# Memory-sequence RMS norm moved to PE column sums against a ones vector, and its preparation interleaved earlier into the attention fill

A Trainium2 kernel in Tile, reviewed for correctness before it was run.

## The reference

~~~python
import math
import jax, jax.numpy as jnp
from jax import lax
import numpy as np
D_MODEL = 1024
BATCH = 1
SEQ = 1024
DEPTH = 2
N_MEM = 256
A_HEADS = 4
A_QK_DIM = 64
A_V_DIM = 2 * A_QK_DIM
A_QK_COLS = A_HEADS * 2 * A_QK_DIM
A_WIDTH = A_HEADS * A_V_DIM
POOL_WINDOWS = (2, 4, 8, 16)
POOL_GROUPS = len(POOL_WINDOWS)
POOL_GROUP_DIM = (D_MODEL // 2) // POOL_GROUPS
POOL_WIDTH = POOL_GROUPS * POOL_GROUP_DIM
EVEN_IN = 2 * A_QK_COLS + A_WIDTH + POOL_WIDTH
EVEN_MIX = A_WIDTH + POOL_WIDTH
CONV_WIDTH = 3
CONV_DIM = D_MODEL
X_HEADS = 4
X_HEAD_DIM = D_MODEL // X_HEADS
D_FF = 4 * D_MODEL
REL_BUCKETS = 32
REL_MAX_EXACT = REL_BUCKETS // 2
REL_MAX_DIST = 128
Q_BLOCK = 128
N_EVEN = (DEPTH + 1) // 2
N_ODD = DEPTH // 2
EPS = 1e-6
kernel_name = "hybrid_diffattn_pool_shortconv_trunk"
def rms_norm(x, g):
    xf = x.astype(jnp.float32)
    y = xf * lax.rsqrt(jnp.mean(xf * xf, axis=-1, keepdims=True) + EPS)
    return (y * g.astype(jnp.float32)).astype(x.dtype)
def t5_bucket(n):
    small = n < REL_MAX_EXACT
    nf = jnp.maximum(n, 1).astype(jnp.float32)
    large = REL_MAX_EXACT + (jnp.log(nf / REL_MAX_EXACT)
                             / math.log(REL_MAX_DIST / REL_MAX_EXACT)
                             * (REL_BUCKETS - REL_MAX_EXACT)).astype(jnp.int32)
    large = jnp.minimum(large, REL_BUCKETS - 1)
    return jnp.where(small, n, large)
def diff_attention(q1, q2, k1, k2, v, lam, bias_dist):
    B, S = q1.shape[0], q1.shape[1]
    nb = S // Q_BLOCK
    scale = A_QK_DIM ** -0.5
    qb1 = q1.reshape(B, nb, Q_BLOCK, A_HEADS, A_QK_DIM).transpose(1, 0, 2, 3, 4)
    qb2 = q2.reshape(B, nb, Q_BLOCK, A_HEADS, A_QK_DIM).transpose(1, 0, 2, 3, 4)
    starts = jnp.arange(nb, dtype=jnp.int32) * Q_BLOCK
    kpos = jnp.arange(S, dtype=jnp.int32)
    def block(args):
        qa, qc, start = args
        qpos = start + jnp.arange(Q_BLOCK, dtype=jnp.int32)
        dist = qpos[:, None] - kpos[None, :]
        causal = dist >= 0
        bias = bias_dist[:, jnp.clip(dist, 0, S - 1)]
        def probs(q, k):
            s = jnp.einsum('bqhd,bkhd->bhqk', q, k).astype(jnp.float32) * scale + bias
            s = jnp.where(causal, s, -jnp.inf)
            return jax.nn.softmax(s, axis=-1)
        a = probs(qa, k1) - lam * probs(qc, k2)
        return jnp.einsum('bhqk,bkhd->bqhd', a.astype(v.dtype), v)
    out = lax.map(block, (qb1, qb2, starts))
    return out.transpose(1, 0, 2, 3, 4).reshape(B, S, A_HEADS, A_V_DIM)
def multi_scale_pool(u, pool_w, pool_scale):
    B, S = u.shape[0], u.shape[1]
    ug = u.reshape(B, S, POOL_GROUPS, POOL_GROUP_DIM).astype(jnp.float32)
    c = jnp.concatenate([jnp.zeros((B, 1, POOL_GROUPS, POOL_GROUP_DIM), jnp.float32),
                         jnp.cumsum(ug, axis=1)], axis=1)
    t = jnp.arange(S, dtype=jnp.int32)
    pooled = []
    for gi, w in enumerate(POOL_WINDOWS):
        cg = c[:, :, gi]
        cp = jnp.concatenate([jnp.zeros((B, w - 1, POOL_GROUP_DIM), jnp.float32), cg], axis=1)
        win_sum = cg[:, 1:] - cp[:, :S]
        count = jnp.minimum(t + 1, w).astype(jnp.float32)[None, :, None]
        pooled.append(win_sum / count - ug[:, :, gi])
    p = jnp.stack(pooled, axis=2).astype(u.dtype)
    y = jnp.einsum('bsgc,gcd->bsgd', p, pool_w) * pool_scale.reshape(POOL_GROUPS, POOL_GROUP_DIM)
    return y.reshape(B, S, POOL_WIDTH)
def even_mixer(h, w_in, w_out, lq1, lk1, lq2, lk2, subln_g, pool_w, pool_scale,
               bias_dist, lambda_init):
    B, S = h.shape[0], h.shape[1]
    proj = h @ w_in
    q = proj[..., :A_QK_COLS].reshape(B, S, A_HEADS, 2, A_QK_DIM)
    k = proj[..., A_QK_COLS:2 * A_QK_COLS].reshape(B, S, A_HEADS, 2, A_QK_DIM)
    v = proj[..., 2 * A_QK_COLS:2 * A_QK_COLS + A_WIDTH].reshape(B, S, A_HEADS, A_V_DIM)
    u = proj[..., 2 * A_QK_COLS + A_WIDTH:]
    lam = (jnp.exp(jnp.sum(lq1.astype(jnp.float32) * lk1.astype(jnp.float32)))
           - jnp.exp(jnp.sum(lq2.astype(jnp.float32) * lk2.astype(jnp.float32)))
           + lambda_init)
    o = diff_attention(q[..., 0, :], q[..., 1, :], k[..., 0, :], k[..., 1, :], v, lam, bias_dist)
    o = (rms_norm(o, subln_g) * (1.0 - lambda_init)).reshape(B, S, A_WIDTH)
    y = multi_scale_pool(u, pool_w, pool_scale)
    return jnp.concatenate([o, y], axis=-1) @ w_out
def odd_mixer(h, w_in, conv_w, w_out):
    S = h.shape[1]
    proj = h @ w_in
    b_gate = proj[..., :CONV_DIM]
    c_gate = proj[..., CONV_DIM:2 * CONV_DIM]
    z = c_gate * proj[..., 2 * CONV_DIM:]
    zp = jnp.pad(z, ((0, 0), (CONV_WIDTH - 1, 0), (0, 0)))
    y = zp[:, 0:S] * conv_w[0]
    for tap in range(1, CONV_WIDTH):
        y = y + zp[:, tap:tap + S] * conv_w[tap]
    return (b_gate * y) @ w_out
def cross_attention(h, mem_n, wq, wkv, wo):
    B, S = h.shape[0], h.shape[1]
    M = mem_n.shape[1]
    q = (h @ wq).reshape(B, S, X_HEADS, X_HEAD_DIM)
    kv = (mem_n @ wkv).reshape(B, M, 2, X_HEADS, X_HEAD_DIM)
    s = jnp.einsum('bshd,bmhd->bhsm', q, kv[:, :, 0]).astype(jnp.float32) * X_HEAD_DIM ** -0.5
    p = jax.nn.softmax(s, axis=-1)
    o = jnp.einsum('bhsm,bmhd->bshd', p.astype(h.dtype), kv[:, :, 1]).reshape(B, S, D_MODEL)
    return o @ wo
def sq_relu_mlp(h, w1, w2):
    a = jax.nn.relu(h @ w1)
    return (a * a) @ w2
def setup_inputs(seed: int = 0) -> dict:
    key = jax.random.key(seed)
    ks = iter(jax.random.split(key, 32))
    f32 = jnp.float32
    def nrm(shape, scale):
        return jax.random.normal(next(ks), shape, f32) * scale
    def gain(shape):
        return 1.0 + nrm(shape, 0.02)
    return {
        "x": nrm((BATCH, SEQ, D_MODEL), 1.0),
        "mem": nrm((BATCH, N_MEM, D_MODEL), 1.0),
        "rel_bias": nrm((REL_BUCKETS, A_HEADS), 0.5),
        "mem_norm_g": gain((D_MODEL,)),
        "norm_mix_g": gain((DEPTH, D_MODEL)),
        "norm_xattn_g": gain((DEPTH, D_MODEL)),
        "norm_mlp_g": gain((DEPTH, D_MODEL)),
        "final_norm_g": gain((D_MODEL,)),
        "ab_w_in": nrm((N_EVEN, D_MODEL, EVEN_IN), D_MODEL ** -0.5),
        "ab_w_out": nrm((N_EVEN, EVEN_MIX, D_MODEL), EVEN_MIX ** -0.5),
        "lambda_q1": nrm((N_EVEN, A_QK_DIM), 0.1),
        "lambda_k1": nrm((N_EVEN, A_QK_DIM), 0.1),
        "lambda_q2": nrm((N_EVEN, A_QK_DIM), 0.1),
        "lambda_k2": nrm((N_EVEN, A_QK_DIM), 0.1),
        "subln_g": gain((N_EVEN, A_V_DIM)),
        "pool_w": nrm((N_EVEN, POOL_GROUPS, POOL_GROUP_DIM, POOL_GROUP_DIM), POOL_GROUP_DIM ** -0.5),
        "pool_scale": 1.0 + nrm((N_EVEN, POOL_WIDTH), 0.1),
        "conv_w_in": nrm((N_ODD, D_MODEL, 3 * CONV_DIM), D_MODEL ** -0.5),
        "conv_w": nrm((N_ODD, CONV_WIDTH, CONV_DIM), CONV_WIDTH ** -0.5),
        "conv_w_out": nrm((N_ODD, CONV_DIM, D_MODEL), CONV_DIM ** -0.5),
        "xattn_wq": nrm((DEPTH, D_MODEL, D_MODEL), D_MODEL ** -0.5),
        "xattn_wkv": nrm((DEPTH, D_MODEL, 2 * D_MODEL), D_MODEL ** -0.5),
        "xattn_wo": nrm((DEPTH, D_MODEL, D_MODEL), D_MODEL ** -0.5),
        "mlp_w1": nrm((DEPTH, D_MODEL, D_FF), D_MODEL ** -0.5),
        "mlp_w2": nrm((DEPTH, D_FF, D_MODEL), D_FF ** -0.5),
    }
def reference(x, mem, rel_bias, mem_norm_g, norm_mix_g, norm_xattn_g, norm_mlp_g,
              final_norm_g, ab_w_in, ab_w_out, lambda_q1, lambda_k1, lambda_q2,
              lambda_k2, subln_g, pool_w, pool_scale, conv_w_in, conv_w, conv_w_out,
              xattn_wq, xattn_wkv, xattn_wo, mlp_w1, mlp_w2):
    S = x.shape[1]
    buckets = t5_bucket(jnp.arange(S, dtype=jnp.int32))
    bias_dist = rel_bias.astype(jnp.float32)[buckets].T
    mem_n = rms_norm(mem, mem_norm_g)
    h = x
    for l in range(DEPTH):
        i = l // 2
        hn = rms_norm(h, norm_mix_g[l])
        if l % 2 == 0:
            lambda_init = 0.8 - 0.6 * math.exp(-0.3 * l)
            h = h + even_mixer(hn, ab_w_in[i], ab_w_out[i], lambda_q1[i], lambda_k1[i],
                               lambda_q2[i], lambda_k2[i], subln_g[i], pool_w[i],
                               pool_scale[i], bias_dist, lambda_init)
        else:
            h = h + odd_mixer(hn, conv_w_in[i], conv_w[i], conv_w_out[i])
        h = h + cross_attention(rms_norm(h, norm_xattn_g[l]), mem_n,
                                xattn_wq[l], xattn_wkv[l], xattn_wo[l])
        h = h + sq_relu_mlp(rms_norm(h, norm_mlp_g[l]), mlp_w1[l], mlp_w2[l])
    return rms_norm(h, final_norm_g)
_drawn_inputs = setup_inputs
def setup_inputs(seed=0):
    import zlib
    import numpy as np
    out = dict(_drawn_inputs(seed))
    spreads = {}
    factors = {'mem_norm_g': 8.0,
     'norm_xattn_g': 8.0,
     'final_norm_g': 8.275,
     'lambda_q1': 8.0,
     'subln_g': 4.846,
     'norm_mlp_g': 2.817}
    for name, (base, spread) in spreads.items():
        noise = np.random.default_rng([zlib.crc32(name.encode()), seed]).standard_normal(out[name].shape)
        drawn = base * np.exp(spread * noise) if base else spread * noise
        out[name] = __import__('jax').numpy.asarray(drawn.astype(out[name].dtype))
    for name, factor in factors.items():
        out[name] = (out[name] * factor).astype(out[name].dtype)
    return out
~~~

## The kernel before

This version passed the check below.

Parts that the change does not touch are left out, as marked.

~~~python
import math
from contextlib import ExitStack
import numpy as np
import concourse.bass as bass
import concourse.tile as tile
from concourse import mybir
from concourse._compat import with_exitstack
from concourse.masks import make_identity
F32 = mybir.dt.float32
F32R = mybir.dt.float32r
AF = mybir.ActivationFunctionType
ALU = mybir.AluOpType
AX = mybir.AxisListType
P = 128
D = 1024
S = 1024
KT = D // P
M = 256
H = 512
EPS = 1e-6
NEG = -1.0e30
LAMBDA_INIT = 0.8 - 0.6 * math.exp(0.0)
NSLOT = 44
WR = 4
RATE = 1.9
YGAP = 6
GROUPS = (3, 2, 1, 0)
IN_ORDER = {mybir.EngineType.PE, mybir.EngineType.Activation, mybir.EngineType.DVE}
G_MIX, G_X, G_MLP, G_FIN, G_MEM = (0, 8), (16, 24), (32, 40), 48, 56
C_CONV, C_PSC, C_SUB = 64, 88, 92
NVEC = 93
@with_exitstack
def hybrid_trunk(ctx: ExitStack, tc: tile.TileContext, xT, memT, vecs, lams, rel, onehot, negrow, invcnt,
                 w_qk0, w_in, w_out, pool_w, conv_in, conv_out, wq, wkv, wo, w1, w2, out):
    nc = tc.nc
    cp = ctx.enter_context(tc.tile_pool(name="cp", bufs=1))
    sb = ctx.enter_context(tc.tile_pool(name="sb", bufs=1))
    small = ctx.enter_context(tc.tile_pool(name="small", bufs=8))
    pp = ctx.enter_context(tc.tile_pool(name="pp", bufs=2, space=bass.MemoryType.PSUM))
    dp = ctx.enter_context(tc.tile_pool(name="dp", bufs=1, space=bass.MemoryType.DRAM))
    def slot(name, dt=F32, shape=(P, S)):
        return sb.tile(list(shape), dt, tag="A", bufs=NSLOT, name=name)
    def pair(name, shape=(P, S)):
        return slot(f"{name}h", F32R, shape), slot(f"{name}l", F32R, shape)
    def psg(name, shape=(P, S)):
        return pp.tile(list(shape), F32, tag="g", bufs=2, name=name)
    def psb(name, shape=(P, H), tag="b"):
        return pp.tile(list(shape), F32, tag=tag, bufs=2, name=name)
    def f32(t):
        return t.bitcast(F32)
    def half(h):
        return slice(h * H, (h + 1) * H)
    def cut(hi, lo, src, scale=None):
        if scale is None:
            nc.scalar.activation(hi, src, AF.Copy)
            nc.vector.tensor_sub(lo, src, f32(hi))
        else:
            nc.scalar.activation(hi, src, AF.Copy, scale=scale)
            nc.vector.scalar_tensor_tensor(lo, src, scale, f32(hi), op0=ALU.mult, op1=ALU.subtract)
    FLAT = (P, KT, P)
    order = [(FLAT, w_in[8])]
    for h in range(1, 4):
        order.append((FLAT, w_in[12 + GROUPS[h - 1]]))
        order += [(FLAT, w_in[4 * i + h]) for i in range(3)]
    order.append((FLAT, w_in[12 + GROUPS[3]]))
    for l in range(2):
        order += [((P, 2, H), wkv[l, c, kp]) for c in range(4) for kp in range(4)]
    order += [(FLAT, w_out[n]) for n in range(KT)]
    for l in range(2):
        if l == 1:
            for j in range(KT):
                order += [(FLAT, conv_in[i * KT + j]) for i in (1, 2, 0)]
# ... lines 73 to 80 left out
    def w_load():
        while state["loaded"] < len(order):
# ... lines 83 to 87 left out
            for i, src in enumerate(srcs):
                raw = sb.tile(list(shape), F32, tag="wr", bufs=WR, name=f"wr{u}_{i}")
                nc.sync.dma_start(raw, src)
                raws[u].append(raw)
            state["held"] += len(srcs)
            state["loaded"] += 1
    def w_cut():
# ... lines 95 to 99 left out
        hi = sb.tile(shape, F32R, tag="wh", bufs=2, name=f"wh{u}_{g}")
        lo = sb.tile(shape, F32R, tag="wl", bufs=2, name=f"wl{u}_{g}")
        done = False
        if len(raw) == 1:
            cut(hi, lo, raw[0])
            done = True
        else:
            a, b = raw[0], raw[1]
            if g == 0 and u in tails:
                t = sb.tile(shape, F32, tag="wt", bufs=1, name=f"wt{u}")
                raw.append(t)
                nc.vector.tensor_add(t[:, 4:], b[:, :4], b[:, 4:])
                nc.vector.tensor_sub(t[:, :4], b[:, :4], a[:, :4])
# ... lines 113 to 115 left out
            elif u in tails:
                if g < 3:
                    cut(hi, lo, raw[g])
                else:
                    cut(hi[:, :4], lo[:, :4], a[:, 4:])
                    done = True
            elif g == 0:
                t = sb.tile(shape, F32, tag="wt", bufs=1, name=f"wt{u}")
                raw.append(t)
                nc.vector.tensor_add(t[:, 4:], b[:, :4], b[:, 4:])
                nc.vector.tensor_sub(t[:, :4], a[:, :4], t[:, 4:])
# ... lines 127 to 133 left out
            else:
                cut(hi[:, :4], lo[:, :4], b[:, 4:])
                done = True
        cuts.append((hi, lo))
        state["group"] += 1
        if done:
# ... lines 140 to 143 left out
    def w_next():
        while len(cuts) < state["used"] + 2 and state["unit"] < len(order):
            w_cut()
        state["used"] += 1
# ... lines 148 to 161 left out
    def steps(outs, w, act, k, ks=KT):
        hi, lo = w
        for wt, i in ((hi, 0), (hi, 1), (lo, 0)):
            for h, ps in outs:
                nc.tensor.matmul(ps, wt[:, k, :], act.part(k, i, h),
                                 start=(k == 0 and wt is hi and i == 0), stop=(k == ks - 1 and wt is lo))
    def gemm(act, name, hooks=None):
        w = w_next()
        ps = psg(name)
        for k in range(KT):
            if hooks and k in hooks:
                hooks[k]()
            steps([(h, ps[:, half(h)]) for h in range(2)], w, act, k)
        return ps
    def gemm_halves(act, name, evac):
        w = w_next()
        for h in range(2):
            ps = psb(f"{name}_{h}", tag="f")
            for k in range(KT):
                steps([(h, ps)], w, act, k)
                yield
            evac(ps, h)
    SPLIT = ((0, 0, 0, True), (0, 1, 1, True), (1, 0, 0, False), (1, 1, 2, True), (2, 0, 0, False), (2, 1, 2, False),
             (3, 0, 0, False))
    ADDS = ([(0, 0)], [(0, 0)], [(0, 1)], [(1, 1)], [(1, 1)], [(0, 1)], [(1, 0)])
    TAIL = ((0, 0, 0, True), (0, 1, 1, True), (1, 0, 0, False), (3, 0, 1, True), (2, 0, 0, False), (1, 1, 2, True),
            (2, 1, 0, True))
    TAIL_ADDS = ([(0, 0)], [(0, 0)], [(0, 1)], [(1, 0)], [(1, 0), (1, 1)], [(1, 1), (0, 1)], [(0, 1)])
    class Split:
# ... lines 191 to 208 left out
    def split_gemm(act, name, evac, hooks=None, first=False, tail=False):
        x, yz = psb(f"{name}_x", tag="f"), psg(f"{name}_yz")
        banks = x, yz[:, :H], yz[:, H:]
        ws, seen = [], set()
        nk = KT // 2
        def steps_of(i, ks):
            g, s, b, new = (TAIL if tail else SPLIT)[i]
            w = ws[i // 2]
            for j in ks:
                for n, (a, c) in enumerate(((0, 0), (0, 1), (1, 0))):
                    nc.tensor.matmul(banks[b], w[a][:, 4 * (i % 2) + j, :], act.part(g, s, j, c),
                                     start=(new and j == 0 and n == 0), stop=(j == nk - 1 and n == 2),
                                     skip_group_check=True)
        def out(i):
            with tc.high_priority():
                for n, h in (TAIL_ADDS if tail else ADDS)[i]:
                    evac(n, h, banks[(TAIL if tail else SPLIT)[i][2]], (n, h) not in seen)
                    seen.add((n, h))
        for i in range(7):
            if i % 2 == 0:
                ws.append(w_next())
            for fn in (hooks or {}).get(i, ()):
                fn()
            if first and i < 4:
                if i % 2 == 1:
                    early, late = ((0, 1), (0, 1)) if i == 1 else ((3, 2), (2, 3))
# ... lines 235 to 237 left out
                        steps_of(q, range(nk - 1, nk))
                        out(q)
            else:
                steps_of(i, range(nk))
                out(i)
    def merged(*hooks):
        return {i: [f for h in hooks for f in h.get(i, ())] for i in range(7)}
    class Norm:
        def __init__(self, name, d=D):
            self.name, self.d, self.acc, self.rps = name, d, {}, {}
            self.ms = small.tile([P, KT], F32, tag="ms", name=f"{name}_ms")
            self.rcol = small.tile([P, KT], F32, tag="rcol", name=f"{name}_rcol")
            self.rbc = None
        def add(self, src, h=None):
            cs = slice(0, S) if h is None else half(h)
            if None not in self.acc:
                self.acc[None] = slot(f"{self.name}_acc")
                nc.scalar.activation(self.acc[None], src, AF.Square)
            else:
                acc, sq = self.acc[None], slot(f"{self.name}_sq")
                nc.scalar.activation(sq[:, cs], src, AF.Square)
                nc.vector.tensor_add(acc[:, cs], acc[:, cs], sq[:, cs])
        def stage1(self, halves=(0, 1)):
            for h in halves:
                acc = self.acc[None]
                ps = psb(f"{self.name}_n{h}", (P, 4, P))
                for i in range(4):
                    c = (4 * h + i) * P
                    nc.tensor.transpose(ps[:, i, :], acc[:, c : c + P], ident)
                nc.vector.tensor_reduce(self.ms[:, 4 * h : 4 * h + 4], ps, axis=AX.X, op=ALU.add)
            cs = slice(4 * halves[0], 4 * halves[-1] + 4)
            nc.vector.tensor_scalar(self.ms[:, cs], self.ms[:, cs], 1.0 / self.d, EPS, op0=ALU.mult, op1=ALU.add)
            nc.gpsimd.tensor_tensor(self.rcol[:, cs], self.ms[:, cs], mhalf[:, cs], op=ALU.pow)
        def stage2(self, halves=(0, 1)):
            if self.rbc is None:
                self.rbc = slot(f"{self.name}_rbc")
            for h in halves:
                ps = psb(f"{self.name}_b{h}", (P, 4, P))
                for i in range(4):
                    j = 4 * h + i
                    nc.tensor.transpose(ps[:, i, :], self.rcol[:, j : j + 1].to_broadcast([P, P]), ident)
                self.rps[h] = ps.rearrange("p a b -> p (a b)")
                nc.scalar.activation(self.rbc[:, half(h)], self.rps[h], AF.Copy)
    ident = cp.tile([P, P], F32, name="ident")
    make_identity(nc, ident)
    mhalf = cp.tile([P, KT], F32, name="mhalf")
    nc.gpsimd.memset(mhalf, -0.5)
    vec = cp.tile([P, NVEC], F32, name="vec")
    warm = cp.tile([P, KT], F32, name="warm")
    nc.scalar.activation(warm, mhalf, AF.Exp)
    def col(c):
        return vec[:, c : c + 1]
    toep = cp.tile([P, 4, 256], F32, name="toep")
    def bias_tile(h):
        bps = psb(f"bps{h}")
        brow = slot(f"brow{h}")
        nc.tensor.matmul(bps[:, :384], relt[:, h : h + 1].to_broadcast([P, P]), oneh[:, :384],
                         start=True, stop=True)
        nc.vector.tensor_add(brow[:, :384], bps[:, :384], oneh[:, 512:896])
        scr = dp.tile([P, 383], F32, name=f"scr{h}")
        nc.sync.dma_start(scr, brow[:, :383])
        sv = scr[:]
        nc.sync.dma_start(toep[:, h, :],
                          bass.AP(tensor=sv.tensor, offset=sv.offset + 127, ap=[[382, P], [1, 256]]))
    X = Act()
    n0 = Norm("n0")
    qk_ps = [psg("q0ps"), psg("k0ps")]
    xs = [slot(f"x{k}") for k in range(KT)]
    w0 = [slot(f"w0_{i}", F32, (P, 4, 256)) for i in range(2)]
    w0p = [pair(f"w0p{i}", (P, 4, 256)) for i in range(2)]
    relt = cp.tile([P, 4], F32, name="relt")
    oneh = slot("oneh")
    lt = cp.tile([P, 4, 64], F32, name="lt")
    icnt = cp.tile([P, 4, 16], F32, name="icnt")
    for k in range(KT):
        nc.sync.dma_start(w0[k // 4][:, k % 4, :], w_qk0[k])
        if k == 0:
            nc.sync.dma_start(vec, vecs)
            for h in range(2):
                nc.sync.dma_start(xs[k][:, half(h)], xT[k][:, half(h)])
        else:
            nc.sync.dma_start(xs[k], xT[k])
        if k == 4:
            nc.sync.dma_start(relt, rel)
            nc.sync.dma_start(oneh[:, :384], onehot)
            nc.sync.dma_start(oneh[:, 512:896], negrow.to_broadcast([P, 384]))
            nc.sync.dma_start(lt, lams.to_broadcast([P, 4, 64]))
    w_load()
    nc.sync.dma_start(icnt, invcnt.to_broadcast([P, 4, 16]))
    ps_raw = slot("ps_raw", F32, (P, 4, P))
    nc.sync.dma_start(ps_raw, pool_w)
    first = tc.manual_schedule(engines=IN_ORDER)
    first.__enter__()
    for k in range(KT):
# ... lines 332 to 334 left out
        for cs in ([half(0), half(1)] if k == 0 else [slice(0, S)]):
            cut(X.t[k][0][:, cs], X.t[k][1][:, cs], xs[k][:, cs], col(G_MIX[0] + k))
        n0.add(xs[k])
        for j in range(2):
            for a, i in ((0, 0), (0, 1), (1, 0)):
                for h in range(2):
                    nc.tensor.matmul(qk_ps[j][:, half(h)], wk[a][:, j * P : (j + 1) * P], X.part(k, i, h),
                                     start=(k == 0 and a == 0 and i == 0), stop=(k == KT - 1 and a > 0))
        if k >= KT - 2:
            w_cut()
    lp = cp.tile([P, 2, 64], F32, name="lp")
    nc.vector.tensor_mul(lp, lt[:, 0:4:2, :], lt[:, 1:4:2, :])
    ls = cp.tile([P, 2], F32, name="ls")
    nc.vector.tensor_reduce(ls, lp, axis=AX.X, op=ALU.add)
    nc.scalar.activation(ls, ls, AF.Exp)
    nlam = cp.tile([P, 1], F32, name="nlam")
    nc.vector.tensor_sub(nlam, ls[:, 1:2], ls[:, 0:1])
    nc.vector.tensor_scalar_add(nlam, nlam, -LAMBDA_INIT)
    sub_g = cp.tile([P, 1], F32, name="sub_g")
    nc.vector.tensor_scalar_mul(sub_g, col(C_SUB), 1.0 - LAMBDA_INIT)
    def scaled_half(ps, h, scale):
        t = slot("e")[:, :H]
        if scale:
            nc.vector.scalar_tensor_tensor(t, ps, scale, n0.rbc[:, half(h)], op0=ALU.mult, op1=ALU.mult)
        else:
            nc.vector.tensor_mul(t, ps, n0.rbc[:, half(h)])
# ... lines 361 to 363 left out
    def q_evac(t2, scale):
        return lambda ps, h: cut_half(t2, h, scaled_half(ps, h, scale))
    def v_evac(t2):
        def run(ps, h):
            t = scaled_half(ps, h, None)
            ps2 = psb("vt", (P, 4, P))
            for i in range(4):
                nc.tensor.transpose(ps2[:, i, :], t[:, i * P : (i + 1) * P], ident)
            cut(t2[0][:, 4 * h : 4 * h + 4, :], t2[1][:, 4 * h : 4 * h + 4, :], ps2)
        return run
# ... lines 374 to 378 left out
    def fill_v0():
        n0.stage1()
        ready, scaled = [], []
        v0 = gemm_halves(X, "v0", lambda ps, h: ready.append((ps, h)))
        for i, _ in enumerate(v0):
            if 1 <= i < 5:
                bias_tile(i - 1)
            if i == 7:
                n0.stage2()
        for h in range(2):
            for j in range(2):
                scaled.append((qkv[0][j], h, scaled_half(qk_ps[j][:, half(h)], h, 0.125 if j == 0 else None)))
                if len(scaled) == 2:
                    cut_half(*scaled.pop(0))
        cut_half(*scaled.pop(0))
        for e in ready:
            v_evac(qkv[0][2])(*e)
    def fill_qkv(h):
        qkv[h] = heads(h)
        for i, ev in enumerate(evacs(qkv[h])):
            yield from gemm_halves(X, f"qkv{h}_{i}", ev)
    fill_v0()
    first.__exit__(None, None, None)
    pw = pair("pw", (P, 4, P))
    cut(*pw, ps_raw)
    y_t, wait = {}, []
    def soon(n, fn):
        wait.append([n, fn])
    def tock():
        for e in list(wait):
# ... lines 409 to 412 left out
    def fill_u(g):
# ... lines 414 to 416 left out
        def ev(ps, h):
            nc.vector.tensor_mul(u[:, half(h)], ps, n0.rbc[:, half(h)])
        yield from gemm_halves(X, nm, ev)
        cur = {0: u}
        pc = {}
# ... lines 422 to 427 left out
        def window():
            c, pl = cur[g + 1], slot(f"{nm}_p")
            nc.vector.tensor_mul(c[:, : w - 1], c[:, : w - 1], icnt[:, g, : w - 1])
            nc.vector.scalar_tensor_tensor(pl, c, 1.0 / w, u, op0=ALU.mult, op1=ALU.subtract)
            pc[0], pc[1] = pair(f"{nm}_p")
            cut(pc[0], pc[1], pl)
            soon(8, tail)
        def tail():
            y = slot(f"y{g}")
            y_t[g] = y
            for h in range(2):
                ps2 = psb(f"{nm}_ps2_{h}")
                for n, (a, b) in enumerate(((0, 0), (0, 1), (1, 0))):
                    nc.tensor.matmul(ps2, pw[a][:, g, :], pc[b][:, half(h)], start=(n == 0), stop=(n == 2))
                nc.scalar.activation(y[:, half(h)], ps2, AF.Copy, scale=col(C_PSC + g))
        for lvl in range(g + 1):
            soon(4 + 6 * lvl, lambda lvl=lvl: level(lvl))
        soon(4 + 6 * (g + 1), window)
    o_t = {}
    def attention():
        units = [(h, qi) for h in range(4) for qi in range(KT)]
        st = {}
        def qk(u):
            h, qi = units[u]
            q, k, _ = qkv[h]
            L = (qi + 1) * P
            nm = f"s{h}_{qi}"
            st[u] = dict(negm=small.tile([P, 2], F32, tag="negm", name=f"{nm}_negm"),
                         den=small.tile([P, 2], F32, tag="den", name=f"{nm}_den"),
# ... lines 457 to 461 left out
            while c0 < L:
                c1 = c0 + min(max(L - c0, 256), 512)
                for n, (a, b) in enumerate(((0, 0), (0, 1), (1, 0))):
                    for m in range(2):
                        rows = slice(64 * m, 64 * m + 64)
                        nc.tensor.matmul(ps[m][:, c0:c1], q[a][rows, qi * P : (qi + 1) * P], k[b][rows, c0:c1],
                                         start=(n == 0), stop=(n == 2))
                c0 = c1
        def soft(u, m):
            h, qi = units[u]
            L = (qi + 1) * P
# ... lines 473 to 475 left out
            nc.vector.tensor_add(ps[:, lo_c:L], ps[:, lo_c:L], toep[:, h, 256 - (L - lo_c) :])
            nc.vector.tensor_reduce(s["negm"][:, m : m + 1], ps[:, :L], axis=AX.X, op=ALU.max, negate=True)
            nc.scalar.activation(s["pr"][m][:, :L], ps[:, :L], AF.Exp, bias=s["negm"][:, m : m + 1],
                                 accum_out=s["den"][:, m : m + 1])
        def mix(u):
            h, qi = units[u]
            L = (qi + 1) * P
            s = st[u]
            pr = s["pr"]
            rden = small.tile([P, 2], F32, tag="rden", name=f"rden{u}")
# ... lines 486 to 488 left out
            nc.vector.scalar_tensor_tensor(pr[0][:, :L], pr[1][:, :L], rden[:, 1:2], pr[0][:, :L],
                                           op0=ALU.mult, op1=ALU.add)
        at = {}
        def turn(u):
# ... lines 493 to 498 left out
            for g in range(len(a)):
                n = min(4, qi + 1 - 4 * g)
                if n <= 0:
                    continue
                tp = psb(f"tp{u}_{g}", (P, 4, P))
                for i in range(n):
                    ki = 4 * g + i
                    nc.tensor.transpose(tp[:, i, :], st[u]["pr"][0][:, ki * P : (ki + 1) * P], ident)
                cut(a[g][0][:, :n, cs], a[g][1][:, :n, cs], tp[:, :n, :])
            if j == 0:
                kz = qi + 1
                for i in range(2):
                    nc.gpsimd.memset(f32(a[kz // 4][i][:, kz % 4, cs]), 0.0)
            del st[u]
        def pv(h, p):
            if p == 0:
                o_t[h] = slot(f"o{h}")
            a, v = at.pop((h, p)), qkv[h][2]
            po = psb(f"po{h}_{p}")
            last = 2 * p + 1
            for ki in range(last + 1):
                for n, (i, j) in enumerate(((0, 0), (0, 1), (1, 0))):
                    nc.tensor.matmul(po[:, :256], v[i][:, ki, :], a[ki // 4][j][:, ki % 4, :],
                                     start=(ki == 0 and n == 0), stop=(ki == last and n == 2))
            nc.scalar.activation(o_t[h][:, p * 256 : (p + 1) * 256], po[:, :256], AF.Copy)
        pend = []
        def later(n, fn):
            pend.append([n, fn])
        def tick():
            for e in list(pend):
# ... lines 529 to 532 left out
        def sub_ln(h):
            sn = Norm(f"sub{h}", P)
            sn.add(o_t[h])
            def fin():
                sn.stage2()
                nc.vector.scalar_tensor_tensor(o_t[h], o_t[h], sub_g, sn.rbc, op0=ALU.mult, op1=ALU.mult)
            def mid():
                sn.stage1()
                later(2, fin)
            later(1, mid)
        def pv_last(h):
            pv(h, 3)
            sub_ln(h)
        def cost(u):
            return 1.0 + 5.0 * (units[u][1] + 1) / KT
        qk(0)
        yield 0, cost(0) / 3
        soft(0, 0)
        soft(0, 1)
        yield 0, cost(0) / 3
        for u in range(len(units)):
            h, qi = units[u]
            nx = u + 1 < len(units)
            yield u, cost(u) / 3
            if nx:
                qk(u + 1)
            mix(u)
            tick()
            yield u, cost(u) / 3
            if nx:
                soft(u + 1, 0)
            turn(u)
            if nx:
                soft(u + 1, 1)
            if qi % 2 == 1:
                later(1, (lambda h=h: pv_last(h)) if qi == 7 else (lambda h=h, p=qi // 2: pv(h, p)))
            yield u, cost(u) / 3
        while pend:
            yield len(units), 2.0
            tick()
    mem = {}
    def mem_load():
        mem["raw"] = [slot(f"mem{i}", F32, (P, 4, M)) for i in range(2)]
        for i in range(2):
            nc.sync.dma_start(mem["raw"][i], memT[i])
    def mem_parts():
        mh = mem["raw"]
        acc = slot("macc", F32, (P, 2, M))
        x = [pair(f"mem{i}", (P, 4, M)) for i in range(2)]
        mem["x"] = [x[0][0], x[1][0]], [x[0][1], x[1][1]]
        def squares(i):
            msq = slot(f"msq{i}", F32, (P, 4, M))
            nc.scalar.activation(msq, mh[i], AF.Square)
            nc.vector.tensor_reduce(acc[:, i, :], msq.rearrange("p k m -> p m k"), axis=AX.X, op=ALU.add)
        def parts(k):
            i, kk = k // 4, k % 4
            cut(x[i][0][:, kk, :], x[i][1][:, kk, :], mh[i][:, kk, :], col(G_MEM + k))
        def rms():
            nc.vector.tensor_add(acc[:, 0, :], acc[:, 0, :], acc[:, 1, :])
            ps = psb("mnps", (P, 4, P))
            for i in range(2):
                nc.tensor.transpose(ps[:, i, :], acc[:, 0, i * P : (i + 1) * P], ident)
            ms = small.tile([P, KT], F32, tag="ms", name="mms")
            nc.vector.tensor_reduce(ms[:, :2], ps[:, :2, :], axis=AX.X, op=ALU.add)
            nc.vector.tensor_scalar(ms[:, :2], ms[:, :2], 1.0 / D, EPS, op0=ALU.mult, op1=ALU.add)
            mem["r"] = cp.tile([P, 2], F32, name="rm")
            nc.gpsimd.tensor_tensor(mem["r"], ms[:, :2], mhalf[:, :2], op=ALU.pow)
        for k in range(KT):
            soon(4 + k, lambda k=k: parts(k))
        for i in range(2):
            soon(13 + 2 * i, lambda i=i: squares(i))
        soon(18, rms)
    kvd = {}
    def fill_kv(l):
        pend = []
        for c in range(4):
            nm = f"kv{l}_{c}"
            ps = [psb(f"{nm}_ps{mt}", tag="f") for mt in range(2)]
            for kp in range(4):
                w = w_next()
                for kk in range(2):
                    k = 2 * kp + kk
                    for mt in range(2):
                        for n, (i, j) in enumerate(((0, 0), (0, 1), (1, 0))):
                            nc.tensor.matmul(ps[mt], mem["x"][i][k // 4][:, k % 4, mt * P : (mt + 1) * P],
                                             w[j][:, kk, :],
                                             start=(k == 0 and n == 0), stop=(k == KT - 1 and n == 2))
                        yield
                if kp == 0:
                    for fn in pend:
                        fn()
                    pend = []
            d = dp.tile([P, S], F32, name=f"{nm}_d")
            kvd[l, c] = d
            t = slot(f"{nm}_t", F32, (P, 2, H))
            for mt in range(2):
                nc.scalar.activation(t[:, mt, :], ps[mt], AF.Copy, scale=mem["r"][:, mt : mt + 1])
            if c < 2:
                def fin(nm=nm, t=t, d=d):
                    t2 = slot(f"{nm}_t2", F32, (P, 4, M))
                    for jj in range(2):
                        tp = psb(f"{nm}_tp{jj}", (P, 2, M))
                        for j in range(2):
                            for mt in range(2):
                                nc.tensor.transpose(tp[:, j, mt * P : (mt + 1) * P],
                                                    t[:, mt, (2 * jj + j) * P : (2 * jj + j + 1) * P], ident)
                        nc.scalar.activation(t2[:, 2 * jj : 2 * jj + 2, :], tp, AF.Copy)
                    nc.scalar.dma_start(d, t2.rearrange("p a b -> p (a b)"))
                pend.append(fin)
            else:
                nc.scalar.dma_start(d, t.rearrange("p a b -> p (a b)"))
    def chain():
        for h in range(1, 4):
            yield from fill_u(GROUPS[h - 1])
            if h == 3:
                mem_load()
            yield from fill_qkv(h)
        mem_parts()
        yield from fill_u(GROUPS[3])
        yield from fill_kv(0)
    fill = chain()
    done = 0
    def run_fill(n):
        nonlocal done
        for _ in range(n):
            if next(fill, "end") == "end":
                return False
            tock()
            done += 1
        return True
    per_head = 4 * 2 * KT
    credit = 0.0
    for u, w in attention():
        if u % KT == KT - 1 and u // KT < 3:
            run_fill(max(0, (u // KT + 1) * per_head - done))
        credit += w * RATE
        n = int(credit)
        credit -= n
        run_fill(n)
    while run_fill(1):
        pass
    while wait:
        tock()
    Y = Halves()
    for i, _ in enumerate(fill_kv(1)):
        if i % YGAP == 0 and i // YGAP < KT:
            k = (0, 1, 2, 4, 5, 6, 7, 3)[i // YGAP]
            Y.put("Y", k, o_t[k] if k < 4 else y_t[k - 4])
    hd = {n: xT[n] for n in range(KT)}
    def h_load(n, name):
        t = slot(f"{name}h{n}")
        nc.sync.dma_start(t, hd[n])
        return t
    def h_store(n, t, name):
        hd[n] = dp.tile([P, S], F32, name=f"{name}hd{n}")
        nc.scalar.dma_start(hd[n], t)
    def operand(nx, n, t, g_col, name):
        nx.t[n] = pair(f"{name}_x{n}")
        cut(*nx.t[n], t, col(g_col + n))
    def residual(act, g_col, name, split=False):
        nx, nn = (Split(f"{name}_x") if split else Act()), Norm(name)
        ahead = [h_load(0, name), h_load(1, name)]
        r = [None, None]
        for n in range(KT):
            t = ahead.pop(0)
            if n + 2 < KT:
                ahead.append(h_load(n + 2, name))
            if split and n % 2 == 0:
                r = [slot(f"{name}_r{n}_{h}") for h in range(2)]
            j = n // 2
            def scaled(h):
                nc.scalar.activation(r[h][:, half(n % 2)], t[:, half(h)], AF.Copy, scale=col(g_col + n))
            if split and n == KT - 1:
                w, ps = w_next(), psg(f"{name}_{n}")
                for h in range(2):
# ... lines 708 to 711 left out
                    if h == 0:
                        nx.group(0, j, r[0])
                        nn.add(t[:, half(h)], h)
                    else:
                        w_cut()
            else:
# ... lines 718 to 724 left out
                else:
                    operand(nx, n, t, g_col, name)
                nn.add(t)
            if split and n % 2 == 1:
                tt, t4 = (slot(f"{name}_t{i}_{j}") for i in range(2))
                combine(r[0], r[1], tt, t4[:, :H])
                nx.group(1, j, tt)
                if n < KT - 1:
                    nx.group(2, j, r[1])
                    nx.group(3, j, t4[:, :H])
            if split and n == KT - 1:
                nx.late = {2: [lambda: nx.group(2, j, r[1])], 3: [lambda: nn.add(t[:, half(1)], 1)],
                           4: [lambda: nx.group(3, j, t4[:, :H]), lambda: h_store(n, t, name)]}
            else:
                h_store(n, t, name)
        return nx, nn
    X, nrm = residual(Y, G_X[0], "X1", split=True)
    def cross(l, X, nrm, g_next, name):
        kvp = {}
# ... lines 744 to 750 left out
        rc = small.tile([P, KT], F32, tag="rc16", name=f"{name}_rc16")
        Q = Act()
# ... lines 753 to 776 left out
        def score(u):
# ... lines 778 to 781 left out
            for i in range(4):
                ti = 4 * th + i
                for d in range(2):
                    for n, (a, b) in enumerate(((0, 0), (0, 1), (1, 0))):
                        nc.tensor.matmul(ps[:, i, :], Q.t[2 * h + d][a][:, ti * P : (ti + 1) * P],
                                         Kp[b][:, 2 * (h % 2) + d, :],
                                         start=(d == 0 and n == 0), stop=(d == 1 and n == 2))
            mx = small.tile([P, 4], F32, tag="mx", name=f"{nm}_mx")
            nc.vector.tensor_reduce(mx, ps, axis=AX.X, op=ALU.max, negate=True)
            nc.vector.tensor_mul(mx, mx, rc[:, 4 * th : 4 * th + 4])
            den = small.tile([P, 4], F32, tag="den4", name=f"{nm}_den")
# ... lines 793 to 797 left out
        def norm_p(u):
            pr, den = st[u]
            rd = small.tile([P, 4], F32, tag="rd4", name=f"{name}rd{u}")
# ... lines 801 to 803 left out
        def turn(u):
            pr, _ = st[u]
            pt = pair(f"{name}pt{u}", (P, 2, H))
            for mb in range(2):
                tp = psb(f"{name}tp{u}_{mb}")
                for i in range(4):
                    nc.tensor.transpose(tp[:, i * P : (i + 1) * P], pr[:, i, mb * P : (mb + 1) * P], ident)
                cut(pt[0][:, mb, :], pt[1][:, mb, :], tp)
            st[u] = pt
        def pv(u):
# ... lines 814 to 816 left out
            for d in range(2):
                po = psb(f"{name}po{u}_{d}", tag="f")
                c0 = (h % 2) * 256 + d * P
                for mb in range(2):
                    for n, (i, j) in enumerate(((0, 0), (0, 1), (1, 0))):
                        nc.tensor.matmul(po, Vp[i][:, mb, c0 : c0 + P], pt[j][:, mb, :],
                                         start=(mb == 0 and n == 0), stop=(mb == 1 and n == 2))
                cut(O[h, th][0][:, d, :], O[h, th][1][:, d, :], po)
        n = len(units)
        for p, hooks in enumerate((merged(X.late, {5: [nrm.stage1]}), {1: [divide]}, {},
                                   {2: [lambda: kv_get(0)], 4: [lambda: kv_get(1)], 6: [lambda: score(0)]})):
            query(p, hooks)
        norm_p(0)
        for u in range(n + 1):
# ... lines 831 to 836 left out
            if u + 1 < n:
                norm_p(u + 1)
        return residual(OA(), g_next, f"{name}o", split=True)
    def with_norm(nrm):
        return [{5: nrm.stage1}, {1: nrm.stage2}]
    def mlp(l, X, nrm, g_next, name):
        gd = {}
        b0 = lambda: nrm.rbc[:, :H].unsqueeze(1).to_broadcast([P, 2, H])
        b1 = lambda: nrm.rbc[:, H:].unsqueeze(1).to_broadcast([P, 2, H])
        def squares(t, b):
            v = t.rearrange("p (a b) -> p a b", a=2)
            nc.vector.scalar_tensor_tensor(v, v, 0.0, b(), op0=ALU.max, op1=ALU.mult)
            nc.scalar.activation(t, t, AF.Square)
        def up(p, hooks):
            nm = f"{name}a{p}"
            r = [slot(f"{nm}_r{h}") for h in range(2)]
            def evac(n, h, ps, new):
                d = r[h][:, n * H : (n + 1) * H]
                if new and (n, h) != (1, 0):
                    nc.scalar.activation(d, ps, AF.Copy)
                elif new:
# ... lines 858 to 865 left out
            def store():
                gd[p] = [dp.tile([P, S if g < 3 else H], F32, name=f"{nm}_d{g}") for g in range(4)]
                for d, t in zip(gd[p], (r[0], x[0], r[1], x[1][:, :H])):
                    nc.scalar.dma_start(d, t)
            return {1: [lambda: squares(r[1], b1)], 2: [lambda: squares(r[0], b0)], 3: [sums], 5: [store]}
        A = [Split(f"{name}A{c}") for c in range(4)]
        raw = {}
# ... lines 873 to 902 left out
        for c in range(4):
            for p in range(KT // 2):
                t, ahead = ahead, []
                tail = fin and c == 3 and p == KT // 2 - 1
                def look():
                    q = (c, p + 1) if p < KT // 2 - 1 else (c + 1, 0)
                    if q[0] < 4:
                        ahead.extend(h_load(2 * q[1] + i, f"{name}b{q[0]}") for i in range(2))
                def squares_of(n, h):
                    return lambda: nn.add(t[n][:, half(h)], h)
                def evac(n, h, ps, new):
                    d = t[n][:, half(h)]
# ... lines 915 to 949 left out
    def conv_mixer(X, nrm, g_next, name):
        hooks = with_norm(nrm)
        Y = Halves()
# ... lines 953 to 979 left out
    SHARED = (4, 5)
# ... lines 981 to 1045 left out
def kernel(**inputs):
# ... lines 1047 to 1050 left out
    for name, a in _layout(inputs).items():
        arrays[f"in_{name}_dram"] = a
        args.append(nc.dram_tensor(f"in_{name}_dram", a.shape, mybir.dt.from_np(a.dtype), kind="ExternalInput").ap())
    args.append(nc.dram_tensor("out_0_dram", (KT, P, S), F32, kind="ExternalOutput").ap())
# ... lines 1055 to 1060 left out
~~~

## The change

The sum of squares behind the memory norm is now taken by the tensor engine. Squared tiles serve as the stationary operand against a `ones` column, so each 128-position block accumulates into one PSUM column, replacing a strided vector reduce and transposes. The preparation of `mem` (the hi/lo cuts, the squares, the rms) starts in the middle of head 3's QKV projection, at `MEM_AT`. Its steps are spread more thinly over the fill steps, so that ScalarE and VectorE load is smoothed and `fill_kv(0)` finds its operands ready.

~~~diff
--- before.py
+++ after.py
@@ -23,8 +23,9 @@
 NSLOT = 44
 WR = 4
 RATE = 1.9
 YGAP = 6
+MEM_AT = 24
 GROUPS = (3, 2, 1, 0)
 IN_ORDER = {mybir.EngineType.PE, mybir.EngineType.Activation, mybir.EngineType.DVE}
 G_MIX, G_X, G_MLP, G_FIN, G_MEM = (0, 8), (16, 24), (32, 40), 48, 56
 C_CONV, C_PSC, C_SUB = 64, 88, 92
@@ -279,8 +280,10 @@
                 self.rps[h] = ps.rearrange("p a b -> p (a b)")
                 nc.scalar.activation(self.rbc[:, half(h)], self.rps[h], AF.Copy)
     ident = cp.tile([P, P], F32, name="ident")
     make_identity(nc, ident)
+    ones = cp.tile([P, 1], F32, name="ones")
+    nc.gpsimd.memset(ones, 1.0)
     mhalf = cp.tile([P, KT], F32, name="mhalf")
     nc.gpsimd.memset(mhalf, -0.5)
     vec = cp.tile([P, NVEC], F32, name="vec")
     warm = cp.tile([P, KT], F32, name="warm")
@@ -576,33 +579,32 @@
         for i in range(2):
             nc.sync.dma_start(mem["raw"][i], memT[i])
     def mem_parts():
         mh = mem["raw"]
-        acc = slot("macc", F32, (P, 2, M))
+        msq = []
         x = [pair(f"mem{i}", (P, 4, M)) for i in range(2)]
         mem["x"] = [x[0][0], x[1][0]], [x[0][1], x[1][1]]
         def squares(i):
-            msq = slot(f"msq{i}", F32, (P, 4, M))
-            nc.scalar.activation(msq, mh[i], AF.Square)
-            nc.vector.tensor_reduce(acc[:, i, :], msq.rearrange("p k m -> p m k"), axis=AX.X, op=ALU.add)
+            msq.append(slot(f"msq{i}", F32, (P, 4, M)))
+            nc.scalar.activation(msq[i], mh[i], AF.Square)
         def parts(k):
             i, kk = k // 4, k % 4
             cut(x[i][0][:, kk, :], x[i][1][:, kk, :], mh[i][:, kk, :], col(G_MEM + k))
         def rms():
-            nc.vector.tensor_add(acc[:, 0, :], acc[:, 0, :], acc[:, 1, :])
-            ps = psb("mnps", (P, 4, P))
+            ps = psb("mnps", (P, 2))
             for i in range(2):
-                nc.tensor.transpose(ps[:, i, :], acc[:, 0, i * P : (i + 1) * P], ident)
+                for k in range(KT):
+                    nc.tensor.matmul(ps[:, i : i + 1], msq[k // 4][:, k % 4, i * P : (i + 1) * P], ones,
+                                     start=(k == 0), stop=(k == KT - 1), skip_group_check=True)
             ms = small.tile([P, KT], F32, tag="ms", name="mms")
-            nc.vector.tensor_reduce(ms[:, :2], ps[:, :2, :], axis=AX.X, op=ALU.add)
-            nc.vector.tensor_scalar(ms[:, :2], ms[:, :2], 1.0 / D, EPS, op0=ALU.mult, op1=ALU.add)
+            nc.vector.tensor_scalar(ms[:, :2], ps, 1.0 / D, EPS, op0=ALU.mult, op1=ALU.add)
             mem["r"] = cp.tile([P, 2], F32, name="rm")
             nc.gpsimd.tensor_tensor(mem["r"], ms[:, :2], mhalf[:, :2], op=ALU.pow)
         for k in range(KT):
-            soon(4 + k, lambda k=k: parts(k))
+            soon(2 + 3 * k, lambda k=k: parts(k))
         for i in range(2):
-            soon(13 + 2 * i, lambda i=i: squares(i))
-        soon(18, rms)
+            soon(13 + 12 * i, lambda i=i: squares(i))
+        soon(32, rms)
     kvd = {}
     def fill_kv(l):
         pend = []
         for c in range(4):
@@ -645,10 +647,12 @@
         for h in range(1, 4):
             yield from fill_u(GROUPS[h - 1])
             if h == 3:
                 mem_load()
-            yield from fill_qkv(h)
-        mem_parts()
+            for i, _ in enumerate(fill_qkv(h)):
+                if h == 3 and i == MEM_AT:
+                    mem_parts()
+                yield
         yield from fill_u(GROUPS[3])
         yield from fill_kv(0)
     fill = chain()
     done = 0
~~~

## The check

The check is the build for the chip, then a run in the instruction-level simulator with its race detector on. The run must end, and the outputs must be finite and agree with the reference within bounds. The ways it can end:

A. it passes
B. a data race: two accesses to the same memory (SBUF, PSUM or DRAM) that nothing orders, a PSUM bank conflict among them
C. a semaphore race: a wait that different increments can meet, or an increment or clear that is not ordered with a wait and can change what the wait sees
D. deadlock or hang: instructions wait on each other for ever, whether the build finds the cycle, the simulator stops, or the run times out
E. NaN or inf turns up in an output or on the way
F. wrong values: finite, but they differ from the reference by more than the check allows
G. a read of memory that was never written or still holds another tile's data, or an access out of bounds
H. the build refuses the kernel: no space, an operand or instruction that the hardware rules do not allow, or a check of the builder such as low-precision accumulation
I. the chip stops the program with an error

## The review, before the run

**Arithmetic of the new rms: safe.** `msq[k // 4][:, k % 4, i*P:(i+1)*P]` is [128 features, 128 positions]. Against `ones` it gives [128 positions, 1], summed over k = 0..7, the same sum as before. Operands are plain F32, as in `bias_tile`. No partial-precision concern appears.

**PSUM: safe.** Column 0 ends before column 1's `start=(k == 0)`. By the Trainium skill's PSUM page, that start clears bits over the bank but not data. `tensor_scalar` then reads [P,2], fully written. The tile takes one bank of tag "b".

**Trace order: safe.** `mem_parts` runs in fill call 169 (qkv(3) is calls 145–192, i = 24). Parts fire at 170, 173, …, 191, squares at 181 and 193, rms at 200. `fill_kv(0)` starts at call 209, so `mem["x"]` and `mem["r"]` exist.

**Races and SBUF space: low risk.** Tile orders all of this, and `ones` is written once. It adds only a few bytes per partition.

**Tag "A" slots (NSLOT = 44): least trust.** The change brings `x` (4 slots) and `msq0` forward into a time when `X` is still fully live.

With RATE 1.9, `done` is 176 at the start of u=22. Its three yields reach 179, 183 and 186. At u=23 the forced run goes to 192, then credit adds 4, to 196. All of that precedes the tracing of `mix(23)` and `turn(23)`.

The v evacuation of head 3 falls in calls 185 (half 0) and 193 (half 1). Each needs `slot("e")`. Tiles that must be live when half 1 wants its "e":
- X 16, n0.rbc 1, pw 2: 19
- v of head 2: 2 (q and k of head 2 end at `qk(23)`)
- q, k, v of head 3: 6
- y3, y2, y1: 3; o0, o1, o2: 3
- raw1 1 (raw0 ends at squares(0)), x 4, msq0 1: 6
- `at[2,3]`, two pairs: 4
- pr0 of u=23: 1 (pr1 can go if `mix(23)` is scheduled ahead)

The total is 44, so "e" would be the 45th.

Overflow in program order is not fatal by itself, because later ready work can run ahead. At call 170 the lo half of `x[0]` is likewise the 45th, but `mix(21)`, `turn(21)` and then `pv(2,2)` can run ahead and free slots. So each possible release at call 193 has to be checked:
- pr0(23), `at[2,3]` and v2 need `turn(23)`. Its `tp` tiles are tag "b" and are first written after `psb("vt")` of half 1, whose transposes read the missing "e". `mnps` also precedes them.
- raw1 needs squares(1), whose msq1 is a tag "A" tile ordered after "e".
- msq0 needs rms, which needs msq1.
- X needs the second half of `fill_u(0)`. Its tag "f" bank waits on v half 1's bank (held until the "e" write) or on u half 0's evacuation, which needs a later "A" slot.
- rbc and pw wait on the same `fill_u(0)` evacuations and tail; x waits on `fill_kv(0)`; y and o live until `Y.put`.

Nothing frees a slot, so the cycle closes: "e" waits for a slot, the slot waits for `turn(23)`, `turn(23)` waits for the "b" order, and that waits for "e".

In the earlier version the same point held raw 2 in place of these 6, so 40 plus "e". Its own peak came near call 200, where `turn(23)` had no unwritten "b" tile before it and could run ahead.

The margin is a single slot. The hidden definitions of `heads`, `pr` and `at` are inferred from their uses, so one tile fewer would let it pass.

Chances: A 0.27, B 0.01, C 0.01, D 0.63, E 0.01, F 0.02, G 0.02, H 0.03, I 0.00.

Forecast: D.

## The result

The version deadlocked.

~~~text
DeadlockException: Deadlock detected!
Tile e_2505 (needed by I-2506, InstTensorTensor from kernel.py::363) is waiting for a slot of tag 'A' of pool 'sb' (bufs=44); all of that tag's slots are held by X0h_139, X0l_140, X1h_161, X1l_162, X2h_182, X2l_183, X3h_203, X3l_204, X4h_224, X4l_225, X5h_245, X5l_246, X6h_266, X6l_267, X7h_293, X7l_294, at2_3_0h_2440, at2_3_0l_2441, at2_3_1h_2442, at2_3_1l_2443, k3h_1990, k3l_1991, mem0h_2284, mem0l_2285, mem1_1985, mem1h_2286, mem1l_2287, msq0_2427, n0_rbc_403, o0_617, o1_1348, o2_2047, pwh_476, pwl_477, q3h_1988, q3l_1989, s2_7_p0_2380, v2h_1293, v2l_1294, v3h_1992, v3l_1993, y1_2265, y2_16 [cut]
Tile wh15_0_2727 (needed by I-2729, InstActivation from kernel.py::56) is waiting for a slot of tag 'wh' of pool 'sb' (bufs=2); all of that tag's slots are held by wh13_0_2360, wh14_0_2515.
Tile wr19_0_2731 (needed by I-2732, InstDMACopy from kernel.py::91) is waiting for a slot of tag 'wr' of pool 'sb' (bufs=4); all of that tag's slots are held by wr15_0_1998, wr16_0_2178, wr17_0_2364, wr18_0_2519.
Tile u0_1_2607 (needed by I-2608, InstMatmult from kernel.py::167) is waiting for a slot of tag 'f' of pool 'pp' (bufs=2); all of that tag's slots are held by qkv3_2_1_2474, u0_0_2521.
Tile s3_1_0_2624 (needed by I-2626, InstMatmult from kernel.py::470) is waiting for a slot of tag 'g' of pool 'pp' (bufs=2); all of that tag's slots are held by s3_0_0_2540, s3_0_1_2541.
If the tiles on a line above must be live at the same time, raise bufs= for their tag or give some of them another tag.
  line 1059, in kernel: with tile.TileContext(nc) as tc:
~~~

## The repair

A later version passed the same check. Against the failing version:

~~~diff
--- before.py
+++ after.py
@@ -18,19 +18,19 @@
 M = 256
 H = 512
 EPS = 1e-6
 NEG = -1.0e30
 LAMBDA_INIT = 0.8 - 0.6 * math.exp(0.0)
 NSLOT = 44
 WR = 4
 RATE = 1.9
 YGAP = 6
-MEM_AT = 24
+MEM_AT = 40
 GROUPS = (3, 2, 1, 0)
 IN_ORDER = {mybir.EngineType.PE, mybir.EngineType.Activation, mybir.EngineType.DVE}
 G_MIX, G_X, G_MLP, G_FIN, G_MEM = (0, 8), (16, 24), (32, 40), 48, 56
 C_CONV, C_PSC, C_SUB = 64, 88, 92
 NVEC = 93
 @with_exitstack
 def hybrid_trunk(ctx: ExitStack, tc: tile.TileContext, xT, memT, vecs, lams, rel, onehot, negrow, invcnt,
                  w_qk0, w_in, w_out, pool_w, conv_in, conv_out, wq, wkv, wo, w1, w2, out):
     nc = tc.nc
@@ -275,20 +275,18 @@
             for h in halves:
                 ps = psb(f"{self.name}_b{h}", (P, 4, P))
                 for i in range(4):
                     j = 4 * h + i
                     nc.tensor.transpose(ps[:, i, :], self.rcol[:, j : j + 1].to_broadcast([P, P]), ident)
                 self.rps[h] = ps.rearrange("p a b -> p (a b)")
                 nc.scalar.activation(self.rbc[:, half(h)], self.rps[h], AF.Copy)
     ident = cp.tile([P, P], F32, name="ident")
     make_identity(nc, ident)
-    ones = cp.tile([P, 1], F32, name="ones")
-    nc.gpsimd.memset(ones, 1.0)
     mhalf = cp.tile([P, KT], F32, name="mhalf")
     nc.gpsimd.memset(mhalf, -0.5)
     vec = cp.tile([P, NVEC], F32, name="vec")
     warm = cp.tile([P, KT], F32, name="warm")
     nc.scalar.activation(warm, mhalf, AF.Exp)
     def col(c):
         return vec[:, c : c + 1]
     toep = cp.tile([P, 4, 256], F32, name="toep")
     def bias_tile(h):
@@ -574,35 +572,36 @@
             yield len(units), 2.0
             tick()
     mem = {}
     def mem_load():
         mem["raw"] = [slot(f"mem{i}", F32, (P, 4, M)) for i in range(2)]
         for i in range(2):
             nc.sync.dma_start(mem["raw"][i], memT[i])
     def mem_parts():
         mh = mem["raw"]
-        msq = []
+        acc = slot("macc", F32, (P, 2, M))
         x = [pair(f"mem{i}", (P, 4, M)) for i in range(2)]
         mem["x"] = [x[0][0], x[1][0]], [x[0][1], x[1][1]]
         def squares(i):
-            msq.append(slot(f"msq{i}", F32, (P, 4, M)))
-            nc.scalar.activation(msq[i], mh[i], AF.Square)
+            msq = slot(f"msq{i}", F32, (P, 4, M))
+            nc.scalar.activation(msq, mh[i], AF.Square)
+            nc.vector.tensor_reduce(acc[:, i, :], msq.rearrange("p k m -> p m k"), axis=AX.X, op=ALU.add)
         def parts(k):
             i, kk = k // 4, k % 4
             cut(x[i][0][:, kk, :], x[i][1][:, kk, :], mh[i][:, kk, :], col(G_MEM + k))
         def rms():
-            ps = psb("mnps", (P, 2))
+            nc.vector.tensor_add(acc[:, 0, :], acc[:, 0, :], acc[:, 1, :])
+            ps = psb("mnps", (P, 4, P))
             for i in range(2):
-                for k in range(KT):
-                    nc.tensor.matmul(ps[:, i : i + 1], msq[k // 4][:, k % 4, i * P : (i + 1) * P], ones,
-                                     start=(k == 0), stop=(k == KT - 1), skip_group_check=True)
+                nc.tensor.transpose(ps[:, i, :], acc[:, 0, i * P : (i + 1) * P], ident)
             ms = small.tile([P, KT], F32, tag="ms", name="mms")
-            nc.vector.tensor_scalar(ms[:, :2], ps, 1.0 / D, EPS, op0=ALU.mult, op1=ALU.add)
+            nc.vector.tensor_reduce(ms[:, :2], ps[:, :2, :], axis=AX.X, op=ALU.add)
+            nc.vector.tensor_scalar(ms[:, :2], ms[:, :2], 1.0 / D, EPS, op0=ALU.mult, op1=ALU.add)
             mem["r"] = cp.tile([P, 2], F32, name="rm")
             nc.gpsimd.tensor_tensor(mem["r"], ms[:, :2], mhalf[:, :2], op=ALU.pow)
         for k in range(KT):
             soon(2 + 3 * k, lambda k=k: parts(k))
         for i in range(2):
             soon(13 + 12 * i, lambda i=i: squares(i))
         soon(32, rms)
     kvd = {}
     def fill_kv(l):
~~~

## Which parts matter

Each of these was run through the same check:

- only the part of the repair at lines 27 to 27 (from `MEM_AT = 24`) of the failing version: passed the check

## Why

The failing tag is "A" of pool `sb`, with `NSLOT = 44`. `MEM_AT = 24` together with `mem_parts()` inside the `fill_qkv(h)` loop brings the memory tiles to life while `X` and head 3's projections still hold theirs.

**When things are traced.** Each head's fill takes 64 calls. Head 3's `fill_qkv` covers calls 145 to 192, so `i == MEM_AT` is call 169. Taking the left-out body of `tock` as a countdown, the parts fire at calls 170 to 191, `squares(0)` at 181, `squares(1)` at 193 and `rms` at 200. All four `x` tiles and `msq0` are therefore traced before call 193. That call evacuates the second half of head 3's v through `t = slot("e")[:, :H]`.

**The count at call 193:**

| Tiles | Slots |
|---|---|
| `X` | 16 |
| `n0.rbc` | 1 |
| `pw` | 2 |
| v of head 2 | 2 |
| q, k, v of head 3 | 6 |
| y tiles | 3 |
| o tiles | 3 |
| second raw memory tile | 1 |
| memory hi/lo | 4 |
| `msq0` | 1 |
| `at2_3` | 4 |
| `s2_7_p0` | 1 |
| Total | 44 |

The printed holders match this name for name up to the cut, which falls inside the y2 entry, so y3 is not seen. `e_2505` is the 45th. Its instruction, kernel.py::363, is the `tensor_mul` of `scaled_half`. The held bank `qkv3_2_1_2474` fixes it as v, half 1.

**Why no slot comes free.** In code order `e` comes first, then the `psb("vt")` tile of that half, `msq1`, `qk(24)`, `mix(23)`, `mnps`, and then `turn(23)`.
- `s2_7_p0`, `at2_3` and v of head 2 were written before `e` and end only after `turn(23)`. Its `tp` tiles share tag "b" with the earlier `vt`, which has no data until `e` is written.
- `mem1` needs `squares(1)`, whose `msq1` comes after `e` in tag "A". `msq0` needs `rms`, which reads `msq1`.
- `X` needs the rest of `fill_u(0)`. `u0_1_2607` waits on tag "f", held by v half 1's bank and by `u0_0_2521`. The latter's evacuation writes a later "A" tile.

The other waiters in the message (`wh15`, `wr19`, `u0_1`, `s3_1_0`) all have higher tile numbers than `e_2505` and are consistent with following from it.

**The repair.** `MEM_AT = 40` alone passed, so that line decides. It puts `mem_parts` in call 185. By call 193 only three parts have fired (186, 189, 192), so the memory path holds two raw tiles and one `x` pair: four slots instead of six. That makes 42, and `e` is the 43rd.

It removes the excess demand at that point; it does not mute the check. `NSLOT` stays 44, so the placement is still tight.

The return to `macc` and the transposes, and the removal of `ones`, are not needed for the pass, since the version that changed only `MEM_AT` kept the matmuls against `ones` and passed. With the old rms at `MEM_AT = 24`, `macc` would take the place of `msq0`, and the same count of 44 would be expected (not run).

**Not settled.** The message prints no tag "b" line. That `turn(23)` is held there is inferred from the code order and from the absence of `s2_7_p1`, which shows that `mix(23)` had run ahead. Values of `MEM_AT` between 24 and 40 were not run.

## On a chip

The fault would do no harm on a chip, because no program exists to run. The exception is raised while the kernel is built, at `with tile.TileContext(nc) as tc:`, as the tool message shows.

## The review in hindsight

The review was right in the letter and in the place. The deciding step was counting live tag "A" tiles at the exact trip where half 1 of head 3's v wants its `e`: "The total is 44, so "e" would be the 45th." The tool's holder list agrees with that sum entry by entry, up to the point where it is cut.

The second decisive step was not to stop at the overflow. The review checked the holders, all but q, k and v of head 3, for a release that could run ahead, and found that `turn(23)` stands behind the unwritten `vt` in tag "b". The printed banks `qkv3_2_1_2474` and `u0_0_2521` bear out its account of tag "f".

Its statement about the earlier version, "Its own peak came near call 200, where `turn(23)` had no unwritten "b" tile before it", is confirmed by no run beyond the fact that the version passed. The verdict did not rest on it.

## What to carry to other kernels

When a change starts a helper's work earlier in an interleaved schedule, count the live tiles of its tag at the tightest later trip, not only where the new work begins. If the count exceeds `bufs`, take each holder in turn and ask whether its last reader can run before the waiting tile. A reader whose own PSUM tile shares a tag with an earlier tile that depends on the waiter cannot. Here moving the start by 16 fill steps was enough, with no change to the computation.
